# A change to a kernel

A Trainium2 kernel in Tile. Each change is traced through the code before it is run; then its result is given, and at the end why.

## The inputs

From the reference program:

~~~python
D_MODEL = 1024
BATCH = 1
SEQ = 1024
DEPTH = 1
SB_HEADS = 8
SB_HEAD_DIM = 64
MLA_HEADS = 8
QK_NOPE_DIM = 64
QK_ROPE_DIM = 32
V_HEAD_DIM = 64
Q_LORA_RANK = 256
KV_LORA_RANK = 128
SB_WIDTH = SB_HEADS * SB_HEAD_DIM
MLA_WIDTH = MLA_HEADS * V_HEAD_DIM
D_MIX = SB_WIDTH + MLA_WIDTH
IN_COLS = 3 * SB_WIDTH + Q_LORA_RANK + KV_LORA_RANK + QK_ROPE_DIM
D_FF = 2816
CONV_WIDTH = 3
PLE_DIM = 256
Q_BLOCK = 128
ROPE_THETA = 10000.0
NORM_EPS = 1e-6
MAX_POS_OFFSET = 4096
kernel_name = 'hybrid_stickbreak_mla_block'
_drawn_inputs = setup_inputs
def setup_inputs(seed: int = 0) -> dict:
    key = jax.random.key(seed)
    ks = jax.random.split(key, 24)
    f32 = jnp.float32
    def normal(k, shape, scale):
        return jax.random.normal(k, shape, f32) * scale
    def gain(k, shape):
        return 1.0 + 0.05 * jax.random.normal(k, shape, f32)
    L = DEPTH
    x = normal(ks[0], (BATCH, SEQ, D_MODEL), 1.0)
    p = normal(ks[1], (DEPTH, BATCH, SEQ, PLE_DIM), 1.0)
    offsets = jax.random.randint(ks[2], (BATCH, 1), 0, MAX_POS_OFFSET, dtype=jnp.int32)
    positions = offsets + jnp.arange(SEQ, dtype=jnp.int32)[None, :]
    return {
        'x': x,
        'p': p,
        'positions': positions,
        'w_in': normal(ks[3], (L, D_MODEL, IN_COLS), D_MODEL ** -0.5),
        'g_pre_mix': gain(ks[4], (L, D_MODEL)),
        'g_q_lat': gain(ks[5], (L, Q_LORA_RANK)),
        'w_q_up': normal(ks[6], (L, Q_LORA_RANK, MLA_HEADS * (QK_NOPE_DIM + QK_ROPE_DIM)), Q_LORA_RANK ** -0.5),
        'g_kv_lat': gain(ks[7], (L, KV_LORA_RANK)),
        'w_kv_up': normal(ks[8], (L, KV_LORA_RANK, MLA_HEADS * (QK_NOPE_DIM + V_HEAD_DIM)), KV_LORA_RANK ** -0.5),
        'g_grp_sb': gain(ks[9], (L, SB_WIDTH)),
        'g_grp_mla': gain(ks[10], (L, MLA_WIDTH)),
        'w_o': normal(ks[11], (L, D_MIX, D_MODEL), D_MIX ** -0.5),
        'g_post_mix': gain(ks[12], (L, D_MODEL)),
        'g_pre_ffn': gain(ks[13], (L, D_MODEL)),
        'w_up': normal(ks[14], (L, D_MODEL, 2 * D_FF), D_MODEL ** -0.5),
        'conv_w': normal(ks[15], (L, CONV_WIDTH, 2 * D_FF), CONV_WIDTH ** -0.5),
        'conv_b': normal(ks[16], (L, 2 * D_FF), 0.01),
        'w_down': normal(ks[17], (L, D_FF, D_MODEL), D_FF ** -0.5),
        'g_post_ffn': gain(ks[18], (L, D_MODEL)),
        'w_ple': normal(ks[19], (L, PLE_DIM, D_MODEL), PLE_DIM ** -0.5),
        'g_ple_gate': gain(ks[20], (L, D_MODEL)),
        'w_ple_gate': normal(ks[21], (L, D_MODEL, D_MODEL), D_MODEL ** -0.5),
        'b_ple_gate': normal(ks[22], (L, D_MODEL), 0.01),
        'g_post_ple': gain(ks[23], (L, D_MODEL)),
    }
def setup_inputs(seed=0):
    import zlib
    import numpy as np
    out = dict(_drawn_inputs(seed))
    spreads = {}
    factors = {'conv_b': 7.687, 'g_ple_gate': 6.068, 'b_ple_gate': 64.0}
    for name, (base, spread) in spreads.items():
        noise = np.random.default_rng([zlib.crc32(name.encode()), seed]).standard_normal(out[name].shape)
        drawn = base * np.exp(spread * noise) if base else spread * noise
        out[name] = __import__('jax').numpy.asarray(drawn.astype(out[name].dtype))
    for name, factor in factors.items():
        out[name] = (out[name] * factor).astype(out[name].dtype)
    return out
~~~

## The kernel

This version passes the check below. Parts that the changes do not touch are left out, as marked.

~~~python
import math
from contextlib import ExitStack
import concourse.bass as bass
import concourse.tile as tile
from concourse import mybir
from concourse.masks import make_identity
from concourse._compat import with_exitstack
F32 = mybir.dt.float32
F32R = mybir.dt.float32r
I32 = mybir.dt.int32
AF = mybir.ActivationFunctionType
ALU = mybir.AluOpType
AX = mybir.AxisListType
BF16 = mybir.dt.bfloat16
PSUM = bass.MemoryType.PSUM
P = 128
S = 1024
D = 1024
NT = 8
NK = 8
H = 512
HD = 64
DFF = 2816
NCH = DFF // P
EPS = 1e-6
NEG = -1.0e30
QL = 256
KVL = 128
ROPE = 32
LAT = QL + KVL + ROPE
QW = 96
MLA_SCALE = 96.0 ** -0.5
SB_RATE = 0.75
ML_RATE = (1.2, 0.8)
WO_RATE = (0.6, 0.6, 2.5)
AHEAD = 0.9
EMB_RATE = 1.0
LATER = (500, 0, 0, 2000)
NORM_GROUPS = (((0, 1), (2, 3)), ((0, 1, 2, 3),))
NORM_ACT = ((1, 3), ())
@with_exitstack
def tile_hybrid_block(ctx: ExitStack, tc: tile.TileContext, a: dict, out: bass.AP):
    nc = tc.nc
    act, dve, pool, pe, sp = nc.scalar, nc.vector, nc.gpsimd, nc.tensor, nc.sync
    const = ctx.enter_context(tc.tile_pool(name="const", bufs=1))
    stage = ctx.enter_context(tc.tile_pool(name="stage", bufs=1))
    dram = ctx.enter_context(tc.tile_pool(name="dram", bufs=1, space=bass.MemoryType.DRAM))
    o_dram = dram.tile([8, P, S], F32, name="o_dram")
    x1_dram = dram.tile([NT, P, D], F32, name="x1_dram")
    e_dram = dram.tile([NT, P, D], F32, name="e_dram")
    lat_dram = dram.tile([P, NT, LAT], F32, name="lat_dram")
    q_dram = dram.tile([4, P, NT, 2 * QW], F32, name="q_dram")
    k_dram = dram.tile([4, P, S], F32, name="k_dram")
    kr_dram = dram.tile([ROPE, S], F32, name="kr_dram")
    v_dram = dram.tile([P, NT, H], F32, name="v_dram")
    n0_dram = [dram.tile([2, P, H], F32, name=f"n0_dram{j}") for j in range(4)]
    p1_dram, u_dram = ([dram.tile([P, H], F32, name=f"{x}_dram{c}") for c in range(NCH)]
                       for x in ("p1", "u"))
    f_dram = [dram.tile([P, S], F32, name=f"f_dram{c}") for c in range(NCH)]
    ident = const.tile([P, P], F32, name="ident")
    make_identity(nc, ident)
    ident_r = const.tile([P, P], F32R, name="ident_r")
    ones_r = const.tile([P, 2], F32R, name="ones_r")
    mask_sb = const.tile([P, P], F32R, name="mask_sb")
    mask_ml = const.tile([P, P], F32R, name="mask_ml")
    one_f = const.tile([P, 2], F32, name="one_f")
# ... lines 67 to 69 left out
    def load_const(name, shape, dt=F32):
        t = const.tile(shape, dt, name="c_" + name)
        pool.dma_start(t, a[name])
        return t
    uid = [0]
    def nm(s):
        uid[0] += 1
        return f"{s}_{uid[0]}"
    def split(h, l, src, gain=None, on_pool=False):
        if gain is None:
            act.copy(h, src)
            (pool if on_pool else dve).tensor_tensor(l, src, h, ALU.subtract)
        else:
            act.activation(h, src, AF.Copy, scale=gain)
            dve.scalar_tensor_tensor(l, src, gain, h, ALU.mult, ALU.subtract)
    def load_w(src, width=512):
        w = stage.tile([P, 512], F32, tag="ws", name=nm("ws"), bufs=3)
        dst = w[:, :width]
        if len(src.shape) == 3:
            dst = dst.rearrange("p (a b) -> p a b", a=src.shape[1])
        sp.dma_start(dst, src)
        return w
    def split_w(src, width=512, gain=None, on_pool=False, where=None):
        w = load_w(src, width)
        wh = (where or stage).tile([P, 512], F32R, tag="wh", name=nm("wh"), bufs=4)
        wl = (where or stage).tile([P, 512], F32R, tag="wl", name=nm("wl"), bufs=4)
        split(wh[:, :width], wl[:, :width], w[:, :width], gain, on_pool)
        return wh, wl
    def mm3(ps, lh, ll, rh, rl, start, stop):
        pe.matmul(ps, lh, rh, start=start, stop=False)
        pe.matmul(ps, lh, rl, start=False, stop=False)
        pe.matmul(ps, ll, rh, start=False, stop=stop)
    def rstd_dve(small, ssq, count, n, tag, bufs=None):
        m = small.tile([P, n], F32, tag=tag + "m", name=nm(tag), bufs=bufs)
        y = small.tile([P, n], I32, tag=tag + "r", name=nm(tag), bufs=bufs)
        t = small.tile([P, n], F32, tag=tag + "t", name=nm(tag), bufs=bufs)
        dve.tensor_scalar(m, ssq, 1.0 / count, EPS, ALU.mult, ALU.add)
        dve.tensor_scalar(y, m.bitcast(I32), -0.5, float(0x5F3759DF), ALU.mult, ALU.add)
        y = y.bitcast(F32)
        for _ in range(3):
            if n == 1:
                dve.scalar_tensor_tensor(t, y, m, y, ALU.mult, ALU.mult)
            else:
                dve.tensor_tensor(t, y, y, ALU.mult)
                dve.tensor_tensor(t, t, m, ALU.mult)
            dve.tensor_scalar(t, t, -0.5, 1.5, ALU.mult, ALU.add)
            dve.tensor_tensor(y, y, t, ALU.mult)
        return y
    def rotate(eng, p_, x1, x2, cs, sn, shape):
        t = [p_.tile([P] + shape, F32, tag=f"rt{i}", name=nm("rt")) for i in range(2)]
        eng.tensor_tensor(t[0], x1, sn, ALU.mult)
        eng.tensor_tensor(t[1], x2, sn, ALU.mult)
        eng.tensor_tensor(x1, x1, cs, ALU.mult)
        eng.tensor_tensor(x2, x2, cs, ALU.mult)
        eng.tensor_tensor(x1, x1, t[1], ALU.subtract)
        eng.tensor_tensor(x2, x2, t[0], ALU.add)
    cos_t = const.tile([P, NT, 16], F32, name="cos_t")
    sin_t = const.tile([P, NT, 16], F32, name="sin_t")
    class Fill:
        def __init__(self):
            self.gens = []
            self.credit = 0.0
            self.free = True
        def add(self, g, later=0):
            self.gens.append((g, later))
        def one(self):
            g, later = self.gens[0]
            tc.cur_priority += later
            try:
                r = next(g)
                self.free = r is not None
                if r == "wait":
                    self.credit = 0.0
            except StopIteration:
                self.gens.pop(0)
                self.free = True
            tc.cur_priority -= later
        def step(self, amount=1.0):
            self.credit = self.credit + amount if self.gens else 0.0
            while self.credit >= 1.0 and self.gens:
                self.credit -= 1.0
                self.one()
        def settle(self):
            while self.gens and not self.free:
                self.one()
            self.credit = 0.0
        def drain(self):
            while self.gens:
                self.one()
            self.credit = 0.0
    fill = Fill()
    prepare = Fill()
    now = {}
    def bank():
        return now["bank"]()
    def tmp(dt=F32):
        return now["tmp"](dt)
    big_a = ctx.enter_context(tc.tile_pool(name="big_a", bufs=2, reuse_waits="tile"))
    sb_scope = ExitStack()
    scope_b = ExitStack()
    big_b = scope_b.enter_context(tc.tile_pool(name="big_b", bufs=2, reuse_waits="tile"))
    ata = sb_scope.enter_context(tc.tile_pool(name="attn_a", bufs=1, side="right",
                                              reuse_waits="tile"))
    hTh = [p_.tile([P, 4, S], F32R, tag="b", name=nm("hTh")) for p_ in (big_a, big_b)]
    hTl = [p_.tile([P, 4, S], F32R, tag="b", name=nm("hTl")) for p_ in (big_a, big_b)]
    def sb_tiles(c):
        ks = [ata.tile([P, S], F32R, tag=tag, name=nm(tag), bufs=2) for tag in ("ka", "kb")]
        vt = [ata.tile([P, NT, P], F32R, tag="v", name=nm("v"), bufs=3) for _ in range(2)]
        return {"c": c, "k": ks, "v": vt}
    def w_in_block(ci, k4):
        return a["w_in"][ci, :, k4 * 4:k4 * 4 + 4, :]
    def project(ci, consume, ths=(0, 1), ws=None):
        ws = ws or [split_w(w_in_block(ci, k4)) for k4 in range(2)]
        for th in ths:
# ... lines 184 to 195 left out
    def to_q(tiles):
        def consume(th, ps):
            if th == 0:
                tiles["q"] = (tile4("qa", 2), tile4("qb", 2))
                tiles["qz"] = [[high_q[e][(2 * tiles["c"] + g) % 3] for g in range(2)]
                               for e in range(2)]
            sl = slice(th * H, th * H + H)
            for e in range(2):
                q, z = tiles["q"][e], tiles["qz"][e][th]
                split(z[hs[e], :], q[hs[e], sl], ps[hs[e], :])
                act.copy(q[hs[1 - e], sl], ps[hs[e], :])
        return consume
    def to_k(tiles):
        def consume(th, ps):
            sl = slice(th * H, th * H + H)
            for e in range(2):
                k = tiles["k"][e]
                split(k[hs[e], sl], k[hs[1 - e], sl], ps[hs[e], :])
        return consume
    def to_v(tiles):
        def consume(th, ps):
            vr = ata.tile([P, H], F32, tag="vt", name=nm("vt"), bufs=2)
            act.copy(vr, ps)
            p2 = bank()
            for j in range(4):
                pe.transpose(p2[:, j * P:(j + 1) * P], vr[:, j * P:(j + 1) * P], ident)
            pv = p2.rearrange("p (j e d) -> p j e d", j=4, e=2)
            js = slice(th * 4, th * 4 + 4)
            for e in range(2):
                vt = tiles["v"][e]
                split(vt[:, js, 0:HD], vt[:, js, HD:2 * HD], pv[:, :, e, :])
        return consume
    pairs = [sb_tiles(0)]
    with tc.tile_pool(name="pre", bufs=1) as pre, \
            tc.tile_pool(name="prep", bufs=8, space=PSUM, reuse_waits="tile") as prep:
        def pbank(tag, bufs):
            return prep.tile([P, H], F32, tag=tag, name=nm("pm"), bufs=bufs)
        now["bank"] = lambda: pbank("mm", 5)
        xs = []
        def load_x(ts):
            for t in ts:
                xt = pre.tile([P, D], F32, tag="xt", name=nm("xt"), bufs=6)
                sp.dma_start(xt, a["x"][t * P:(t + 1) * P, :])
                xs.append(xt)
        load_x(range(4))
        first = [load_w(w_in_block(4, 0)), load_w(w_in_block(4, 1)), load_w(w_in_block(8, 0))]
        load_x(range(4, 6))
        g_pre_mix = load_const("g_pre_mix", [P, NK])
        posi = pre.tile([P, NT], I32, name="posi")
        pool.dma_start(posi, a["positions"])
        invf = pre.tile([P, 16], F32, name="invf")
# ... lines 247 to 252 left out
        for op_, dst in ((ALU.is_gt, mask_sb), (ALU.is_ge, mask_ml)):
            mf = pre.tile([P, P], F32, name=nm("mf"))
# ... lines 255 to 258 left out
        def normed(th):
            for ts in NORM_GROUPS[th]:
                n = len(ts)
                ssq = pre.tile([P, n], F32, tag=f"ssq{n}", name=nm("ssq"), bufs=2)
                for i, t in enumerate(ts):
                    junk = pre.tile([P, D], BF16, tag="junk", name=nm("junk"), bufs=1)
# ... lines 265 to 280 left out
        def split_of(w):
            wh = stage.tile([P, 512], F32R, tag="wh", name=nm("wh"), bufs=4)
            wl = stage.tile([P, 512], F32R, tag="wl", name=nm("wl"), bufs=4)
            split(wh, wl, w, None, True)
            return wh, wl
        posf = pre.tile([P, NT], F32, name="posf")
        ang = pre.tile([P, NT, 16], F32, name="ang")
        MAGIC = 12582912.0
# ... lines 289 to 297 left out
        def rotary():
# ... lines 299 to 301 left out
            for dst, off in ((sin_t, 0.0), (cos_t, 0.25)):
                kk = pre.tile([P, NT, 16], F32, tag="kk", name=nm("kk"), bufs=1)
                rr = pre.tile([P, NT, 16], F32, tag="rr", name=nm("rr"), bufs=1)
# ... lines 305 to 308 left out
                for c in parts:
                    pr = pre.tile([P, NT, 16], F32, tag="pr", name=nm("pr"), bufs=1)
# ... lines 311 to 317 left out
        wlh = pre.tile([P, NK, LAT], F32R, name="wlh")
        wll = pre.tile([P, NK, LAT], F32R, name="wll")
        lat = pre.tile([P, NT, LAT], F32, name="lat")
        def latents(th):
            ts = slice(th * 4, th * 4 + 4)
            lss = pre.tile([P, 4, 2], F32, tag="lss", name=nm("lss"), bufs=2)
            for j in range(4):
# ... lines 325 to 331 left out
                j2 = pre.tile([P, QL], BF16, tag="j2", name=nm("j2"), bufs=1)
# ... lines 333 to 352 left out
        for _ in project(4, to_k(pairs[0]), (0,), kws):
            pass
        for _ in project(8, to_v(pairs[0]), (0,), vws):
# ... lines 356 to 364 left out
        for _ in project(4, to_k(pairs[0]), (1,), kws):
            pass
        for _ in project(8, to_v(pairs[0]), (1,), vws):
            pass
    atb = sb_scope.enter_context(tc.tile_pool(name="attn_b", bufs=1, side="right",
                                              reuse_waits="tile"))
    def tile4(tag, bufs):
        return atb.tile([P, S], F32R, tag=tag, name=nm(tag), bufs=bufs)
    def pieces(n):
        return [(0, n)] if n <= H else [(0, n // 2), (n // 2, n)]
    def masked(dst, mask):
        pe.matmul(dst[:, -P:], ident_r, mask, start=False, stop=True)
    def weighted_sum(u, p_, ptr, pav, rate):
        g, w, v = u["g"], u["w"], u["v"]
        av = pav.tile([P, H], F32, tag="av", name=nm("av"))
        last = 4 * g + 3
        def transposed(j):
            tr = one_bank(ptr, "tr")
            for i in range(max(4 * g, j), last + 1):
                c = (i - 4 * g) * P
                pe.transpose(tr[:, c:c + P], w[i][:, j * P:(j + 1) * P], ident)
            return tr
        nxt = transposed(0)
        for j in range(last + 1):
            lo = max(0, j - 4 * g) * P
            tr = nxt
            th = p_.tile([P, H], F32R, tag="th", name=nm("th"), bufs=2)
            tl = p_.tile([P, H], F32R, tag="tl", name=nm("tl"), bufs=2)
# ... lines 393 to 400 left out
        t_ = p_.tile([HD, H], F32, tag="tl", name=nm("tmp"), bufs=2)
# ... lines 402 to 413 left out
        def start(u):
            u["pre"](u)
            return softmax(u)
        for _ in start(units[0]):
# ... lines 418 to 431 left out
    def psum(name, bufs, side="left"):
        cm = tc.tile_pool(name=name, bufs=bufs, space=PSUM, side=side, reuse_waits="tile")
        return cm, cm.__enter__()
    def one_bank(pool_, tag):
        return pool_.tile([P, H], F32, tag=tag, name=nm(tag))
    def cycle(makers):
        n = [0]
        def make():
            n[0] += 1
            return makers[(n[0] - 1) % len(makers)]()
        return make
    ptr = ctx.enter_context(tc.tile_pool(name="ptr", bufs=2, space=PSUM, reuse_waits="tile"))
    pav = ctx.enter_context(tc.tile_pool(name="pav", bufs=1, space=PSUM, reuse_waits="tile"))
    ppj = ctx.enter_context(tc.tile_pool(name="ppj", bufs=1, space=PSUM, reuse_waits="tile"))
    x_cm, px = psum("px", 2)
    y_cm, py = psum("py", 2, "right")
    now["bank"] = cycle([lambda: one_bank(ppj, "pj")] + [lambda: one_bank(px, "pj")] * 2)
    now["tmp"] = lambda dt: atb.tile([P, H], dt, tag="lt", name=nm("lt"), bufs=4)
    def latent_t(j, th, lh, ll):
        src = tmp().rearrange("p (t c) -> p t c", t=4)
        sp.dma_start(src, lat_dram[:, th * 4:th * 4 + 4, j * P:(j + 1) * P])
        ps = bank()
        for t in range(4):
            pe.transpose(ps[:, t * P:(t + 1) * P], src[:, t], ident)
        split(lh, ll, ps)
    def mla_prepare(kv_only):
        if kv_only:
# ... lines 459 to 465 left out
            zs = big_a.tile([P, 4, H], F32R, tag="b", name="lkv")
# ... lines 467 to 497 left out
        for th in range(2):
# ... lines 499 to 503 left out
        for th in range(2):
            ls = lq[th]
            for t in range(4):
                qt = atb.tile([P, 8, QW], F32, tag="qt", name=nm("qt"), bufs=2)
                qf = qt.rearrange("p a b -> p (a b)")
                for i in range(2):
                    ps = bank()
                    for k in range(2):
                        lh = ls[k][:, t * P:(t + 1) * P]
                        ll = ls[k][:, H + t * P:H + (t + 1) * P]
                        mm3(ps[:, :384], lh, ll, wq[i][k][0][:, :384],
                            wq[i][k][1][:, :384], k == 0, k == 1)
                    act.copy(qf[:, i * 384:(i + 1) * 384], ps[:, :384])
                    yield
                tt = th * 4 + t
# ... lines 519 to 523 left out
    high_q = [[atb.tile([P, H], F32R, name=f"qz{e}{i}") for i in range(3)] for e in range(2)]
# ... lines 525 to 528 left out
        for _ in z:
            pass
    kcs = []
    for i in range(2):
        kc = atb.tile([P, S + 1], F32, tag="kc", name=f"kc{i}", bufs=2)
# ... lines 534 to 536 left out
    def sb_softmax(u):
        g, w = u["g"], u["w"]
        z = u["tiles"]
        q, qz, k = z["q"][u["e"]], z["qz"][u["e"]][g], z["k"][u["e"]]
        for i in range(4 * g, 4 * g + 4):
# ... lines 542 to 546 left out
            for c0, c1 in pieces(n):
                sc = one_bank(py, "sc")[:, :c1 - c0]
                pe.matmul(sc, qz[:, zs], k[:, c0:c1], start=True, stop=False)
                pe.matmul(sc, q[:, qs], k[:, c0:c1], start=False, stop=c1 < n)
                if c1 == n:
# ... lines 552 to 557 left out
            dve.tensor_tensor(w[i], w[i], kc[:, S - n + 1:S + 1], ALU.mult)
            fill.step(SB_RATE)
            yield
    units = []
    def sb_pre(u):
        c, g, e = u["c"], u["g"], u["e"]
        if e == 0 and g == 0:
            fill.drain()
            sb_pre.o = atb.tile([P, S], F32, tag="o", name=nm("o"), bufs=1)
            if c < 3:
                z = sb_tiles(c + 1)
                pairs.append(z)
                for ci, f_ in ((c + 5, to_k), (c + 9, to_v), (c + 1, to_q)):
                    fill.add(project(ci, f_(z)), LATER[0])
            else:
                fill.add(mla_prepare(True), LATER[0])
        u["tiles"] = pairs[c]
        u["v"] = lambda j: pairs[c]["v"][e][:, j, :]
        u["out"] = sb_pre.o
        u["o"] = sb_pre.o[hs[e], g * H:(g + 1) * H]
        u["w"] = {i: atb.tile([P, (i + 1) * P], F32, tag=f"w{i}", name=nm(f"w{i}"))
                  for i in range(4 * g, 4 * g + 4)}
    for c in range(4):
        for e in range(2):
            for g in range(2):
                units.append({"c": c, "e": e, "g": g, "pre": sb_pre})
        units[-1]["post"] = lambda u: pool.dma_start(o_dram[u["c"]], u["out"])
    run_units(units, sb_softmax, atb, ptr, pav, (SB_RATE, SB_RATE))
    fill.drain()
    scope_b.close()
    x_cm.__exit__(None, None, None)
    mq_cm = tc.tile_pool(name="mla_q", bufs=1, reuse_waits="tile")
    mq = mq_cm.__enter__()
    x_cm, px = psum("px2", 1)
    now["bank"] = lambda: one_bank(ppj, "pj")
    sb_scope.close()
    shared = tc.tile_pool(name="shared", bufs=1, side="right", reuse_waits="tile")
    sh = shared.__enter__()
    def gain_row(name):
        t = sh.tile([P, D], F32, tag="gb", name=nm(name), bufs=2)
        sp.dma_start(t, a[name].to_broadcast([P, D]))
        return t
    def halves(p_):
        return [p_.tile([P, NK, H], F32R, tag="b", name=nm("bh")) for _ in range(2)]
    def group_ssq(src, sq, s, ps):
        act.activation(sq, src, AF.Square)
        dve.tensor_reduce(s[0], sq.rearrange("p c t -> p t c"), AX.X, ALU.add)
        split(s[1], s[2], s[0])
        pe.matmul(ps[:, :2], s[1], ones_r, start=True, stop=False)
        pe.matmul(ps[:, :2], s[2], ones_r, start=False, stop=True)
    def o_tile(c0, t):
        src = tmp().rearrange("p (c t) -> p c t", c=4)
        sp.dma_start(src, o_dram[c0:c0 + 4, :, t * P:(t + 1) * P].rearrange("c p t -> p c t"))
        return src
    def group_rstd(c0, ts):
        n = len(ts)
        ssm = sh.tile([P, n], F32, tag=f"ssm{n}", name=nm("ssm"))
        for j, t in enumerate(ts):
            src = o_tile(c0, t)
            sq = tmp().rearrange("p (c t) -> p c t", c=4)
            s_ = [sh.tile([P, P], dt, tag=f"s{i}", name=nm("s"))
                  for i, dt in enumerate((F32, F32R, F32R))]
            ps = bank()
            group_ssq(src, sq, s_, ps)
            dve.tensor_copy(ssm[:, j:j + 1], ps[:, 0:1])
            yield True
        return rstd_dve(sh, ssm, 512, n, f"rg{n}")
    def group_product(c0, ts, consume):
        for dh in range(2):
            ds_ = slice(dh * 512, dh * 512 + 512)
            wo = [split_w(a["w_o"][(c0 + c) * P:(c0 + c + 1) * P, ds_], 512,
                          g_grp[:, c0 + c:c0 + c + 1], where=now.get("wo")) for c in range(4)]
            yield True
            for j, t in enumerate(ts):
                src = o_tile(c0, t)
                oh = tmp(F32R).rearrange("p (c t) -> p c t", c=4)
                ol = tmp(F32R).rearrange("p (c t) -> p c t", c=4)
                act.copy(oh, src)
                pool.tensor_tensor(ol, src, oh, ALU.subtract)
                yield True
                ps = bank()
                for c in range(4):
                    pe.matmul(ps, oh[:, c], wo[c][0], start=c == 0, stop=False)
                    pe.matmul(ps, oh[:, c], wo[c][1], start=False, stop=False)
                yield
                for c in range(4):
                    pe.matmul(ps, ol[:, c], wo[c][0], start=False, stop=c == 3)
                consume(j, t, ds_, dh, ps)
                yield True
    def out_proj_sb(th, rows):
        ts = range(th * 4, th * 4 + 4)
        rsb = yield from group_rstd(0, ts)
        def consume(j, t, ds_, dh, ps):
            act.activation(rows[j][:, ds_], ps, AF.Copy, scale=rsb[:, j:j + 1])
        yield from group_product(0, ts, consume)
    def out_proj_mla(th, rows, h2):
        ts = range(th * 4, th * 4 + 4)
        rm = yield from group_rstd(4, ts)
        def consume(j, t, ds_, dh, ps):
            r = rows[j][:, ds_]
            dve.scalar_tensor_tensor(r, ps, rm[:, j:j + 1], r, ALU.mult, ALU.add)
        yield from group_product(4, ts, consume)
        hd_ = (slice(0, H), slice(H, D))
        def rstd_rows():
            ssq = sh.tile([P, 4], F32, tag="ssq", name=nm("ssq"), bufs=2)
            for j in range(4):
                junk = tmp().bitcast(BF16)
                act.activation(junk, rows[j], AF.Square, accum_out=ssq[:, j:j + 1])
            return rstd_dve(sh, ssq, D, 4, "rn", 2)
        r = rstd_rows()
        for j, t in enumerate(ts):
            dve.scalar_tensor_tensor(rows[j], rows[j], r[:, j:j + 1], g_post_mix, ALU.mult,
                                     ALU.mult)
            for h_ in hd_:
                xt = tmp()
                sp.dma_start(xt, a["x"][t * P:(t + 1) * P, h_])
                pool.tensor_tensor(rows[j][:, h_], rows[j][:, h_], xt, ALU.add)
            pool.dma_start(x1_dram[t], rows[j])
            yield "chain"
        r = rstd_rows()
        for j in range(4):
            for k4, h_ in enumerate(hd_):
                n = tmp()
                dve.scalar_tensor_tensor(n, rows[j][:, h_], r[:, j:j + 1], g_pre_ffn[:, h_],
                                         ALU.mult, ALU.mult)
                ps = bank() if th == 0 else one_bank(ptr, "tr")
                for k in range(4):
                    pe.transpose(ps[:, k * P:(k + 1) * P], n[:, k * P:(k + 1) * P], ident)
                if th == 0:
                    raw = tmp()
                    act.copy(raw, ps)
                    pool.dma_start(n0_dram[j][k4], raw)
                    d = [z[:, k4 * 4:k4 * 4 + 4, j * P:(j + 1) * P] for z in h2]
                    split(d[0], d[1], ps.rearrange("p (k t) -> p k t", k=4))
                    yield "chain"
                elif k4 == 0:
                    ps0 = ps
                else:
                    yield from combined(j, ps0, ps, h2)
    def combined(j, b12, b22, ts_):
        def out(i, src, on_pool=False):
            d = [z[:, :, j * P:(j + 1) * P] for z in ts_[i]]
            split(d[0], d[1], src.rearrange("p (k t) -> p k t", k=4), None, on_pool)
        def raw(k4):
            t = tmp()
            sp.dma_start(t, n0_dram[j][k4])
            return t
        b11 = raw(0)
        t1 = tmp()
        dve.tensor_tensor(t1, b12, b11, ALU.subtract)
        s22 = tmp()
        act.copy(s22, b22)
        t2 = tmp()
        pool.tensor_tensor(t2, s22, t1, ALU.subtract)
        t3 = tmp()
        dve.tensor_tensor(t3, s22, b12, ALU.subtract)
        out("t1", t1, True)
        yield "chain"
        out("t3", t3)
        b21 = raw(1)
        t4 = tmp()
        pool.tensor_tensor(t4, b21, t2, ALU.subtract)
        out("t2", t2)
        out("b22", b22)
        yield "chain"
        out("t4", t4, True)
        yield "chain"
    def embed(th, z):
        wple = [[split_w(a["w_ple"][k * P:(k + 1) * P, i * 512:(i + 1) * 512])
                 for k in range(2)] for i in range(2)]
        pt = []
        for i in range(2):
            t0 = th * H + i * 256
            pt.append(tmp().rearrange("p (t d) -> p t d", t=2))
            sp.dma_start(pt[i], a["p"][t0:t0 + 256, :].rearrange("(t p) d -> p t d", p=P))
        for j in range(2):
            ps = bank()
# ... lines 735 to 737 left out
            split(z[2 * j], z[2 * j + 1], ps)
        yield True
        for t in range(4):
            tk = slice(t * P, t * P + P)
            for i in range(2):
                ps = bank()
                for k in range(2):
                    mm3(ps, z[2 * k][:, tk], z[2 * k + 1][:, tk], wple[i][k][0],
                        wple[i][k][1], k == 0, k == 1)
                es = tmp()
                act.copy(es, ps)
                pool.dma_start(e_dram[th * 4 + t, :, i * 512:(i + 1) * 512], es)
                yield True
    def embed_early():
        z = big_a.tile([P, 4, H], F32R, tag="b", name="pe")
        yield from embed(0, [z[:, i] for i in range(4)])
    def embed_late():
        yield from embed(1, [sh.tile([P, H], F32R, tag=x, name=nm("pe"), bufs=b)
                             for x, b in (("uf", 3),) * 3 + (("t2", 6),)])
    def by_turns(a_, b_, rate):
        credit = 0.0
        for r in a_:
            credit += rate if r == "chain" else 0.0
            yield r
            while credit >= 1.0:
                credit -= 1.0
                yield next(b_, True)
        yield from b_
    def up_block(v, c, k4):
        return a["w_up"][v * NCH + c, :, k4 * 4:k4 * 4 + 4, :]
    def up_product(ps, w, b, start):
        for k in range(4):
            ks = slice(k * P, k * P + P)
            pe.matmul(ps, w[0][:, ks], b[0][:, k], start=start and k == 0, stop=False,
                      skip_group_check=not start)
            pe.matmul(ps, w[0][:, ks], b[1][:, k], start=False, stop=False,
                      skip_group_check=not start)
        yield
        for k in range(4):
            ks = slice(k * P, k * P + P)
            pe.matmul(ps, w[1][:, ks], b[0][:, k], start=False, stop=k == 3,
                      skip_group_check=not start)
    def up_sums(raw, s):
        a21, a22, a11 = (raw(1, 0), raw(1, 1), raw(0, 0))
        pool.tensor_tensor(s[0], a21, a22, ALU.add)
        pool.tensor_tensor(s[1], s[0], a11, ALU.subtract)
        pool.tensor_tensor(s[2], a11, a21, ALU.subtract)
        return (s[1], False), (s[0], False), (s[2], True), (a22, True)
    def up_sum_4(raw, s1, dst):
        pool.tensor_tensor(dst, raw(0, 1), s1, ALU.subtract)
        return ((dst, True),)
    def first_up_sums():
        s = [now["wo"].tile([P, 512], F32, tag="wh", name=nm("s"), bufs=4) for _ in range(3)]
        raw = lambda v, k4: load_w(up_block(v, 0, k4))
        some = up_sums(raw, s)
        def splits(slots):
            last = sh.tile([P, H], F32, tag="uf", name=nm("uf"), bufs=3)
            res = []
            for src, on_pool in some + up_sum_4(raw, s[1], last):
                w = [stage.tile([P, 512], F32R, tag=x, name=nm(x), bufs=4)
                     for x in ("wh", "wl")] if len(res) < 4 else [z[:, 0] for z in slots]
                split(w[0], w[1], src, None, on_pool)
                res.append(w)
            return res
        return splits
    def up_first(h2):
        todo = [(c, k4) for c in range(NCH) for k4 in range(2)]
        ready = []
        for c in range(NCH):
            ps = now["up"]()
            for k4 in range(2):
                while len(ready) < 3 and todo:
                    ready.append(split_w(up_block(0, todo[0][0], todo.pop(0)[1])))
                b = [z[:, k4 * 4:k4 * 4 + 4] for z in h2]
                yield from up_product(ps, ready.pop(0), b, k4 == 0)
                t = sh.tile([P, H], F32, tag="uf", name=nm("uf"), bufs=3)
                act.copy(t, ps)
                pool.dma_start((p1_dram, u_dram)[k4][c], t)
                yield True if k4 else None
            if c == NCH - 4:
                now["splits"] = first_up_sums()
    with tc.tile_pool(name="mla", bufs=1, side="right", reuse_waits="tile") as ml:
        now["up"] = bank
        now["tmp"] = lambda dt: sh.tile([P, H], dt, tag="t2", name=nm("t2"), bufs=6)
        kts = [[(mq if i < 2 else ml).tile([P, S], F32R, name=nm("kt")) for _ in range(2)]
               for i in range(3)]
        turn = {}
        def mt(tag, shape, dt, bufs):
            i = turn.get(tag, 0)
            turn[tag] = (i + 1) % bufs
            p_ = mq if i < (2 if tag == "ld" else 1) else ml
            return p_.tile(shape, dt, tag=f"{tag}{i}", name=nm(tag))
# ... lines 830 to 832 left out
        def load_q(pr):
            g, c = pr // 4, pr % 4
            t = mt("qld", [P, 4, 2 * QW], F32, 2)
            sp.dma_start(t, q_dram[c, :, 4 * g:4 * g + 4, :])
            loads["q", pr] = t
        def load_k(pr):
            g, c = pr // 4, pr % 4
            n = (g + 1) * H
            for e in range(2):
                t = mt("ld", [P, S], F32, 3)
                sp.dma_start(t[:HD, :n], k_dram[c, e * HD:(e + 1) * HD, :n])
                if 2 * pr + e - 8 * g < 3:
                    sp.dma_start(t[HD:QW, :n], kr_dram[:, :n])
                loads["k", 2 * pr + e] = t
        def load_v(pr):
            g, c = pr // 4, pr % 4
            n = 4 * g + 4
            t = mt("ld", [P, NT, P], F32, 3)
            sp.dma_start(t[:, :n], v_dram[:, :n, c * P:(c + 1) * P])
            loads["v", pr] = t
        def make_k(n):
            t = loads.pop(("k", n))
            g = n // 8
            rows = QW if n - 8 * g < 3 else HD
            w = (g + 1) * H
            h, l = kts[n % 3]
            act.copy(h[:rows, :w], t[:rows, :w])
            yield
            pool.tensor_tensor(l[:rows, :w], t[:rows, :w], h[:rows, :w], ALU.subtract)
            yield
        def make_v(n):
            t = loads["v", n // 2]
            e, j = n % 2, 4 * (n // 8) + 4
            z = ml.tile([P, NT, P], F32R, tag="v", name=nm("v"), bufs=3)
            src = t[:, :j, e * HD:(e + 1) * HD]
            act.copy(z[:, :j, :HD], src)
            pool.tensor_tensor(z[:, :j, HD:], src, z[:, :j, :HD], ALU.subtract)
            vs_[n] = z
            yield
        def make_q(n):
            t = loads["q", n // 2]
            e = n % 2
            h, l = [mt("q" + x, [P, H], F32R, 2) for x in "hl"]
            ps = ptr.tile([P, H], F32, tag="tr", name=nm("tr"))
            for i in range(4):
                pe.transpose(ps[:QW, i * P:(i + 1) * P], t[:, i, e * QW:(e + 1) * QW], ident)
            act.activation(h[:QW], ps[:QW, :], AF.Copy, scale=MLA_SCALE)
            dve.scalar_tensor_tensor(l[:QW], ps[:QW, :], MLA_SCALE, h[:QW], ALU.mult,
                                     ALU.subtract)
            qs_[n] = (h, l)
            yield
        def ml_pre(u):
# ... lines 885 to 887 left out
            if e == 0:
                ml_pre.o = ml.tile([P, H], F32, tag="o", name=nm("o"), bufs=2)
# ... lines 890 to 901 left out
            u["k"], u["q"] = kts[n % 3], qs_[n]
            u["v"] = lambda j: vs_[n][:, j, :]
            u["out"] = ml_pre.o
            u["o"] = ml_pre.o[hs[e], :]
            g = u["g"]
            first = n == 0
            u["w"] = {i: (mq if first else ml).tile([P, (i + 1) * P], F32, tag=f"w{i % 4}",
                                                    name=nm(f"w{i}"), bufs=1 if first else 2)
                      for i in range(4 * g, 4 * g + 4)}
            if n == 8:
# ... lines 912 to 915 left out
        whole = lambda p_: p_.tile([P, 2, H], F32, tag="sc2", name=nm("sc"))
        part = lambda: one_bank(py, "sc").rearrange("p (a b) -> p a b", a=1)
        score = (cycle([part, part, lambda: whole(px)]),
                 cycle([lambda: whole(px), lambda: whole(py_[0])]))
        def ml_softmax(u):
            g, w = u["g"], u["w"]
            (qh, ql), (kh, kl) = u["q"], u["k"]
            sm = stage.tile([P, 4], F32, tag="sm", name=nm("sm"), bufs=2)
            for i in range(4 * g, 4 * g + 4):
# ... lines 925 to 928 left out
                for m, (c0, c1) in enumerate(ps):
                    dst = sc[:, m, :c1 - c0]
                    pe.matmul(dst, qh[:QW, qs], kh[:QW, c0:c1], start=True, stop=False)
                    pe.matmul(dst, qh[:QW, qs], kl[:QW, c0:c1], start=False, stop=False)
                    pe.matmul(dst, ql[:QW, qs], kh[:QW, c0:c1], start=False, stop=c1 < n)
# ... lines 934 to 937 left out
                mx = stage.tile([P, 1], F32, tag="mx", name=nm("mx"), bufs=4)
                dve.tensor_reduce(mx, al, AX.XY, ALU.max, negate=True)
                act.activation(w[i].rearrange("p (a b) -> p a b", a=np_), al, AF.Exp, bias=mx,
                               accum_out=sm[:, i % 4:i % 4 + 1])
                prepare.step()
                fill.step(ML_RATE[g])
                yield
            rs = stage.tile([P, 4], F32, tag="rs", name=nm("rs"), bufs=2)
            dve.reciprocal(rs, sm)
            u["rs"] = [stage.tile([P, 4], F32R, tag="rs" + x, name=nm("rs"), bufs=2) for x in "hl"]
            dve.tensor_copy(u["rs"][0], rs)
            dve.tensor_tensor(u["rs"][1], rs, u["rs"][0], ALU.subtract)
        h2 = []
        def ml_post(u):
            if u["e"] == 1:
                g = u["g"]
                pool.dma_start(o_dram[4 + u["c"] // 2, :, g * H:(g + 1) * H], u["out"])
            if u["n"] == 7:
                h2.append(halves(big_a))
                fill.add(by_turns(out_proj_mla(0, rows0, h2[0]),
                                  embed_late(), EMB_RATE), LATER[2])
                fill.add(up_first(h2[0]), LATER[3])
        load_k(0)
        load_q(0)
# ... lines 962 to 967 left out
        rows0 = [sh.tile([P, D], F32, tag="s4", name=nm("row"), bufs=4) for _ in range(4)]
        fill.add(out_proj_sb(0, rows0), LATER[1])
        fill.add(embed_early(), LATER[1])
        units = [{"n": n, "c": n % 8, "e": n % 2, "g": n // 8, "pre": ml_pre, "post": ml_post}
                 for n in range(16)]
        run_units(units, ml_softmax, ml, ptr, pav, ML_RATE)
        fill.settle()
    mq_cm.__exit__(None, None, None)
    x_cm.__exit__(None, None, None)
    y_cm[0].__exit__(None, None, None)
    px = ctx.enter_context(tc.tile_pool(name="px3", bufs=2, space=PSUM, reuse_waits="tile"))
    py = ctx.enter_context(tc.tile_pool(name="py3", bufs=2, space=PSUM, side="right",
                                        reuse_waits="tile"))
    now["bank"] = cycle([lambda: one_bank(py, "mm"), lambda: one_bank(pav, "av"),
                         lambda: one_bank(ppj, "pj")])
    now["up"] = cycle([lambda: one_bank(px, "mm"), lambda: one_bank(px, "mm"),
                       lambda: one_bank(py, "mm")])
    tp_cm = tc.tile_pool(name="tp", bufs=1, reuse_waits="tile")
    tp = tp_cm.__enter__()
    tb = {i: [tp.tile([P, 4, H], F32R, name=i + x) for x in "hl"]
          for i in ("t1", "t2", "t3", "t4", "b22")}
    with tc.tile_pool(name="wo", bufs=1, side="right", reuse_waits="tile") as wo_:
        now["wo"] = wo_
        rows1 = [sh.tile([P, D], F32, tag="s4", name=nm("row"), bufs=4) for _ in range(4)]
        for _ in out_proj_sb(1, rows1):
            fill.step(WO_RATE[0])
        for r in out_proj_mla(1, rows1, tb):
            fill.step(WO_RATE[1 + (r == "chain")])
        fill.drain()
        slots = [big_a.tile([P, NK, H], F32R, tag="b", name=nm("ws")) for _ in range(2)]
        ready = now["splits"](slots)
    now["bank"] = cycle([lambda: one_bank(px, "mm"), lambda: one_bank(py, "mm"),
                         lambda: one_bank(pav, "av"), lambda: one_bank(px, "mm"),
                         lambda: one_bank(py, "mm"), lambda: one_bank(ppj, "pj")])
    shared.__exit__(None, None, None)
    with tc.tile_pool(name="up", bufs=1, side="right", reuse_waits="tile") as up:
        turn = [1]
        def up_split(src, on_pool):
            i = turn[0] % NK
            turn[0] += 1
            w = [z[:, i] for z in slots]
            split(w[0], w[1], src, None, on_pool)
            return w
        def up_tile(tag, n, bufs):
            return up.tile([P, n], F32, tag=tag, name=nm(tag), bufs=bufs)
        def up_weights():
            for c in range(1, NCH):
                def raw(v, k4):
                    t = up_tile("wr", 512, 6)
                    sp.dma_start(t.rearrange("p (a b) -> p a b", a=4), up_block(v, c, k4))
                    return t
                s = [up_tile("s", 512, 4) for _ in range(4)]
                for src, on_pool in up_sums(raw, s) + up_sum_4(raw, s[1], s[3]):
                    yield up_split(src, on_pool)
        def conv(v, c, u):
            y = up_tile(f"y{v}", S, 2)
            ci = v * NCH + c
            act.activation(y, u, AF.Identity, bias=conv_b[:, ci:ci + 1], scale=conv_w[:, ci, 2:3])
            for d in (1, 2):
                dve.scalar_tensor_tensor(y[:, d:], u[:, :S - d], conv_w[:, ci, 2 - d:3 - d],
                                         y[:, d:], ALU.mult, ALU.add)
            return y
        weights = up_weights()
        ready.append(next(weights))
        for c in range(NCH):
            p1 = up_tile("p1", H, 2)
            sp.dma_start(p1, p1_dram[c])
            u = [up_tile(f"u{v}", S, 2) for v in range(2)]
            sp.dma_start(u[0][:, :H], u_dram[c])
            py_, pz_ = bank(), bank()
            q = [up_tile(f"q{i}", H, 2) for i in range(2)]
            def times(ps, b, start=False):
                for _ in up_product(ps, ready.pop(0), tb[b], start):
                    pass
                ready.extend(w for w in [next(weights, None)] if w)
            times(py_, "t2", True)
            dve.tensor_tensor(q[0], p1, py_, ALU.add)
            times(pz_, "t1", True)
            times(py_, "t3")
            dve.tensor_tensor(q[1], p1, py_, ALU.add)
            dve.tensor_tensor(u[1][:, H:], q[1], pz_, ALU.add)
            times(py_, "t4")
            dve.tensor_tensor(u[1][:, :H], p1, py_, ALU.add)
            times(pz_, "b22")
            dve.tensor_tensor(u[0][:, H:], q[0], pz_, ALU.add)
            y = [conv(v, c, u[v]) for v in range(2)]
# ... lines 1054 to 1057 left out
    big_c = ctx.enter_context(tc.tile_pool(name="big_c", bufs=2, reuse_waits="tile"))
    rp = ctx.enter_context(tc.tile_pool(name="rows", bufs=1, reuse_waits="tile"))
    def bcast(name):
        t = rg.tile([P, D], F32, tag="gb", name=nm(name), bufs=3)
        sp.dma_start(t, a[name].to_broadcast([P, D]))
        return t
    def row_tile(s="row"):
        return rp.tile([P, D], F32, tag="row", name=nm(s), bufs=4)
    def xl_tile(src, n=D):
        t = rp.tile([P, n], F32, tag="xl", name=nm("xl"), bufs=4)
        sp.dma_start(t, src)
        return t
    def row_rstd(src):
        ssq = rp.tile([P, 1], F32, tag="ssq", name=nm("ssq"), bufs=4)
        junk = rp.tile([P, D], BF16, tag="junk", name=nm("junk"), bufs=1)
        act.activation(junk, src, AF.Square, accum_out=ssq)
        return rstd_dve(rp, ssq, D, 1, "rn", 4)
    def norm_transposed(row, t, dst):
        r = row_rstd(row)
        xs_ = rp.tile([P, D], F32, tag="xs", name=nm("xs"), bufs=2)
        dve.tensor_scalar(xs_, row, r, None, ALU.mult)
        for k4 in range(2):
            ps = one_bank(ptr, "tr")
            for k in range(4):
                kk = k4 * 4 + k
                pe.transpose(ps[:, k * P:(k + 1) * P], xs_[:, kk * P:(kk + 1) * P], ident)
            d = [z[:, k4 * 4:k4 * 4 + 4, t * P:(t + 1) * P] for z in dst]
            split(d[0], d[1], ps.rearrange("p (k t) -> p k t", k=4))
    def residual(row, xt, gain, dst):
        r = row_rstd(row)
        dve.scalar_tensor_tensor(row, row, r, gain, ALU.mult, ALU.mult)
        dve.tensor_tensor(row, row, xt, ALU.add)
        pool.dma_start(dst, row)
    below = tc.tile_pool(name="below", bufs=1, side="right", reuse_waits="tile")
    below.__enter__().tile([P, 11 * S + H], F32, name="below")
    fpool = tc.tile_pool(name="fp", bufs=1, side="right", reuse_waits="tile")
    fp = fpool.__enter__()
    rg = ctx.enter_context(tc.tile_pool(name="gains", bufs=1, reuse_waits="tile"))
    late = {}
    def ffn_down(th):
        rows = [row_tile("fd") for _ in range(4)]
        for dh in range(2):
            ds_ = slice(dh * 512, dh * 512 + 512)
            banks = [bank() for _ in range(4)]
            for c in range(NCH):
                wh, wl = split_w(a["w_down"][c * P:(c + 1) * P, ds_])
                fh = fp.tile([P, H], F32R, tag="fh", name=nm("fh"), bufs=2)
                fl = fp.tile([P, H], F32R, tag="fl", name=nm("fl"), bufs=2)
                fr = fp.tile([P, H], F32, tag="fr", name=nm("fr"), bufs=4)
                sp.dma_start(fr, f_dram[c][:, th * H:th * H + H])
                split(fh, fl, fr)
                for t in range(4):
                    tk = slice(t * P, t * P + P)
                    mm3(banks[t], fh[:, tk], fl[:, tk], wh, wl, c == 0, c == NCH - 1)
                fill.step(0.4)
            for t in range(4):
                if t % 2:
                    act.copy(rows[t][:, ds_], banks[t])
                else:
                    dve.tensor_copy(rows[t][:, ds_], banks[t])
# ... lines 1118 to 1120 left out
        def finish():
            for t in range(4):
                xt = xl_tile(x1_dram[th * 4 + t])
                residual(rows[t], xt, late["g"], x1_dram[th * 4 + t])
                yield
                norm_transposed(rows[t], t, nt)
                yield
# ... lines 1128 to 1134 left out
    gp = ctx.enter_context(tc.tile_pool(name="gp", bufs=1, side="right", reuse_waits="tile"))
    wg = {}
    def gate_weights():
        for dh in range(2):
            for k in range(NK):
# ... lines 1140 to 1142 left out
                else:
                    w = stage.tile([P, 512], F32, tag="ws", name=nm("ws"), bufs=3)
                    sp.dma_start(w, src)
                    wh = gp.tile([P, 512], F32R, tag=f"gh{dh}{k}", name=nm("gh"))
                    wl = gp.tile([P, 512], F32R, tag=f"gl{dh}{k}", name=nm("gl"))
# ... lines 1148 to 1151 left out
    for t in range(NT):
# ... lines 1153 to 1158 left out
        ssq = rp.tile([P, 4], F32, tag="sqs", name=nm("sqs"), bufs=2)
        for n, (c0, c1) in enumerate(zip(cuts, cuts[1:])):
# ... lines 1161 to 1174 left out
            junk = rp.tile([P, H], BF16, tag="jnk", name=nm("junk"), bufs=1)
# ... lines 1176 to 1186 left out
def kernel(**inputs):
# ... lines 1188 to 1191 left out
    def cols(w, n):
        k = w.shape[0] // P
        return np.ascontiguousarray(w.reshape(k, P, n, P).transpose(2, 1, 0, 3))
    def per_part(v):
        return np.ascontiguousarray(v.reshape(-1, P).T)
# ... lines 1197 to 1230 left out
    for name, v in arrays.items():
        v = np.ascontiguousarray(v)
        feed["in_" + name] = v
        aps[name] = nc.dram_tensor("in_" + name, v.shape, mybir.dt.from_np(v.dtype),
                                   kind="ExternalInput").ap()
    out = nc.dram_tensor("out_0_dram", (S, D), F32, kind="ExternalOutput").ap()
# ... lines 1237 to 1241 left out
~~~

## The check

Each version is built for the chip and then run in the instruction-level simulator with its race detector on. The run must end, and the outputs must be finite and agree with the reference within bounds. A version can fail by a data race, a semaphore race, a deadlock, NaN or inf, wrong values, a read of memory that it has not written, or a refusal by the build. The simulator fills memory that was never written with NaN and refuses most reads of bytes that still belong to an earlier tile. Tile gives a tile its slot at its first write; tiles of one tag take their slots in the order in which the code first writes them, while other ready work may be reordered; a deadlock over slots is found when the kernel is built. The race detector takes semaphore waits and drains, with what follows from them, as order. Queue order serves between TensorE's matmuls and transposes, except in the row-tile case below; on another engine it does not order a compute instruction's write after an earlier compute instruction's read, whatever the distance. It also counts as data races, when nothing orders them, two engines on one PSUM bank and 32-partition quadrant, reads included; two matmuls from different row tiles of one tiling mode into one bank and quadrant; and two Pool instructions in which different Q7 cores both read or both write the same 16 partitions, the cores being counted from each operand's start partition. A wait on an engine's compute instruction covers its earlier compute instructions. Most reads of SBUF or PSUM bytes last written under another tensor's name are refused, padding included.

## Change 1, to the kernel above

~~~diff
--- before.py
+++ after.py
@@ -32,7 +32,7 @@
 MLA_SCALE = 96.0 ** -0.5
 SB_RATE = 0.75
 ML_RATE = (1.2, 0.8)
-WO_RATE = (0.6, 0.6, 2.5)
+WO_RATE = (0.5, 2.0)
 AHEAD = 0.9
 EMB_RATE = 1.0
 LATER = (500, 0, 0, 2000)
@@ -53,7 +53,6 @@
     k_dram = dram.tile([4, P, S], F32, name="k_dram")
     kr_dram = dram.tile([ROPE, S], F32, name="kr_dram")
     v_dram = dram.tile([P, NT, H], F32, name="v_dram")
-    n0_dram = [dram.tile([2, P, H], F32, name=f"n0_dram{j}") for j in range(4)]
     p1_dram, u_dram = ([dram.tile([P, H], F32, name=f"{x}_dram{c}") for c in range(NCH)]
                        for x in ("p1", "u"))
     f_dram = [dram.tile([P, S], F32, name=f"f_dram{c}") for c in range(NCH)]
@@ -620,7 +619,7 @@
             ps = bank()
             group_ssq(src, sq, s_, ps)
             dve.tensor_copy(ssm[:, j:j + 1], ps[:, 0:1])
-            yield True
+            yield "chain"
         return rstd_dve(sh, ssm, 512, n, f"rg{n}")
     def group_product(c0, ts, consume):
         for dh in range(2):
@@ -657,6 +656,8 @@
             r = rows[j][:, ds_]
             dve.scalar_tensor_tensor(r, ps, rm[:, j:j + 1], r, ALU.mult, ALU.add)
         yield from group_product(4, ts, consume)
+        if th == 1:
+            now["splits"] = first_up_sums()
         hd_ = (slice(0, H), slice(H, D))
         def rstd_rows():
             ssq = sh.tile([P, 4], F32, tag="ssq", name=nm("ssq"), bufs=2)
@@ -684,23 +685,21 @@
                 for k in range(4):
                     pe.transpose(ps[:, k * P:(k + 1) * P], n[:, k * P:(k + 1) * P], ident)
                 if th == 0:
-                    raw = tmp()
-                    act.copy(raw, ps)
-                    pool.dma_start(n0_dram[j][k4], raw)
                     d = [z[:, k4 * 4:k4 * 4 + 4, j * P:(j + 1) * P] for z in h2]
                     split(d[0], d[1], ps.rearrange("p (k t) -> p k t", k=4))
                     yield "chain"
                 elif k4 == 0:
                     ps0 = ps
                 else:
-                    yield from combined(j, ps0, ps, h2)
-    def combined(j, b12, b22, ts_):
+                    yield from combined(j, ps0, ps, *h2)
+    def combined(j, b12, b22, first, ts_):
         def out(i, src, on_pool=False):
             d = [z[:, :, j * P:(j + 1) * P] for z in ts_[i]]
             split(d[0], d[1], src.rearrange("p (k t) -> p k t", k=4), None, on_pool)
         def raw(k4):
             t = tmp()
-            sp.dma_start(t, n0_dram[j][k4])
+            d = [z[:, k4 * 4:k4 * 4 + 4, j * P:(j + 1) * P] for z in first]
+            pool.tensor_tensor(t.rearrange("p (k t) -> p k t", k=4), d[0], d[1], ALU.add)
             return t
         b11 = raw(0)
         t1 = tmp()
@@ -787,8 +786,15 @@
         pool.tensor_tensor(dst, raw(0, 1), s1, ALU.subtract)
         return ((dst, True),)
     def first_up_sums():
-        s = [now["wo"].tile([P, 512], F32, tag="wh", name=nm("s"), bufs=4) for _ in range(3)]
-        raw = lambda v, k4: load_w(up_block(v, 0, k4))
+        def kept(tag):
+            return now["wo"].tile([P, 512], F32, tag=tag, name=nm("s"), bufs=4)
+        def raw(v, k4):
+            if (v, k4) != (1, 1):
+                return load_w(up_block(v, 0, k4))
+            w = kept("wh")
+            sp.dma_start(w.rearrange("p (a b) -> p a b", a=4), up_block(v, 0, k4))
+            return w
+        s = [kept("wl") for _ in range(3)]
         some = up_sums(raw, s)
         def splits(slots):
             last = sh.tile([P, H], F32, tag="uf", name=nm("uf"), bufs=3)
@@ -814,8 +820,6 @@
                 act.copy(t, ps)
                 pool.dma_start((p1_dram, u_dram)[k4][c], t)
                 yield True if k4 else None
-            if c == NCH - 4:
-                now["splits"] = first_up_sums()
     with tc.tile_pool(name="mla", bufs=1, side="right", reuse_waits="tile") as ml:
         now["up"] = bank
         now["tmp"] = lambda dt: sh.tile([P, H], dt, tag="t2", name=nm("t2"), bufs=6)
@@ -989,10 +993,10 @@
     with tc.tile_pool(name="wo", bufs=1, side="right", reuse_waits="tile") as wo_:
         now["wo"] = wo_
         rows1 = [sh.tile([P, D], F32, tag="s4", name=nm("row"), bufs=4) for _ in range(4)]
-        for _ in out_proj_sb(1, rows1):
-            fill.step(WO_RATE[0])
-        for r in out_proj_mla(1, rows1, tb):
-            fill.step(WO_RATE[1 + (r == "chain")])
+        for r in out_proj_sb(1, rows1):
+            fill.step(WO_RATE[r == "chain"])
+        for r in out_proj_mla(1, rows1, (h2[0], tb)):
+            fill.step(WO_RATE[r == "chain"])
         fill.drain()
         slots = [big_a.tile([P, NK, H], F32R, tag="b", name=nm("ws")) for _ in range(2)]
         ready = now["splits"](slots)
~~~

### Trace

**Step 1. The hunks.**
- `WO_RATE` goes from three entries to two.
- `n0_dram` is no longer declared.
- `group_rstd` yields `"chain"` instead of `True`; it is shared by `out_proj_sb` and `out_proj_mla`, for both values of `th`.
- `out_proj_mla` calls `first_up_sums()` after its last `group_product`, when `th == 1`.
- The `th == 0` path loses the `raw` tile (tag `t2`), its copy and its DMA.
- `combined` gains `first`; its `raw` adds two F32R slices of `h2[0]` on Pool into a `t2` tile.
- `first_up_sums` puts its sums in pool `wo` tag `wl`, and block (1,1) in pool `wo` tag `wh`.
- `up_first` loses its call to `first_up_sums`.
- The two final loops index `WO_RATE[r == "chain"]`, and the second passes `(h2[0], tb)`.

**Step 2. `WO_RATE`.** All printed uses are in the two loops, with a bool index of 0 or 1 into two entries. No index is out of range.

**Step 3. `n0_dram`.** The writer `pool.dma_start(n0_dram[j][k4], raw)` and the reader `sp.dma_start(t, n0_dram[j][k4])` are both removed. No printed line names it any more.

**Step 4. Who listens to the new `"chain"`?** There are three consumers. `Fill.one` computes `r is not None`, so `"chain"` counts like `True`. The final loops only select a rate. The third is `by_turns(out_proj_mla(0, rows0, h2[0]), embed_late(), EMB_RATE)`, whose line is `credit += rate if r == "chain" else 0.0`, with `EMB_RATE = 1.0`. Each chain yield of `out_proj_mla(0)` therefore pulls one item from `embed_late`.

Before the change, the first chain yield came after `yield from group_product(4, ts, consume)`, in the residual loop. Now `rm = yield from group_rstd(4, ts)` yields it four times, for `j = 0..3`, before `group_product` begins.

**Step 5. What do those four items do?** `embed` item 1 builds `wple` by `split_w` for `i` in 0..1 and `k` in 0..1. No `where` is given, so this is four `wh` and four `wl` tiles in `stage`, each tag with `bufs=4`, hence every slot. It then transposes into `z` and yields. Items 2, 3 and 4 are (t=0,i=0), (t=0,i=1) and (t=1,i=0). Still to be traced are (1,1), (2,0), (2,1), (3,0) and (3,1), five matmul groups. They read all four `wple[i][k]` pairs, so none of the eight slots can be released before them.

**Step 6. What comes next in code order?** `group_product(4, ts, ...)` with `dh=0` runs `split_w(a["w_o"]..., where=now.get("wo"))` four times. Which pool is this? `now["wo"] = wo_` is assigned only after the `mla` scope has closed. Can this point be reached earlier?

The generator is queued in `ml_post` at `n == 7`. Ahead of it are `out_proj_sb(0)`, with 4 + 2·(1+4·3) = 30 yields, and `embed_early`, with 9, so about 41 calls with the two endings. The printed softmax steps alone give 32·1.2 = 38.4 credits over units 0 to 7, then 32·0.8 = 25.6 over units 8 to 15. That leaves about 22 calls for this generator. The eight calls of four chains and four embed items are followed by the ninth, which enters `group_product`. Parts of `ml_softmax`, `weighted_sum` and `run_units` are left out; the latter two take a rate and may add calls, which would bring the point earlier. On the printed counts it falls inside the attention phase, where `now.get("wo")` is `None` and `where or stage` chooses `stage`.

**Step 7. Can the embed work run ahead and free the slots?** The new `stage` `wh` tile needs a slot held by `wple`. Other ready work may be reordered, so matmuls such as (t=3,i=0) might run first if their own resources were free. They write `ps = bank()`. In this phase the setting is `now["bank"] = lambda: one_bank(ppj, "pj")`, and `ppj` has `bufs=1`. Tiles of one tag are first written in code order.

During `group_product`, no yield is `"chain"`: they are `True`, `True`, `None`, `True`. `by_turns` thus advances embed no further. All eight `pj` tiles of `group_product`, four for each `dh`, precede the `pj` tile of embed item 5.

The circle is:
- `group_product`'s first `wh` write waits for a `wple` tile's release;
- that release waits for embed matmuls (1,1) to (3,1);
- those need `pj` tiles that come after `group_product`'s `pj` tile;
- that `pj` tile is first written by `pe.matmul(ps, oh[:, c], wo[c][0], ...)`, which needs the blocked `wh`.

Nothing breaks it. Both tags have fixed slot counts, and the `"pj"` cycle with `px` belonged to the earlier phase.

**Step 8. Does the old order show another outlet?** Formerly embed began after both `dh` passes, and `by_turns` finished `b_` before `up_first`, the next user of `stage` `wh`. There was no `stage` split between the first and last embed item. The new yield removes exactly that separation. Fewer calls in the phase could only help if `group_product` began after `now["wo"]` was set, and step 6 counts against that.

**Step 9. The `h2[0]` reads.** `d` slices are `[P, 4, P]`, matching `t.rearrange(...)` on `[P, 512]`. Both operands are in SBUF, so Pool may read them. `split` in the `th == 0` path writes every `j` and `k4`. `slots` takes the two `big_a` slots only after `combined` and the drain are traced, so Tile makes those writes wait for these readers. The sum h + l restores the fp32 value closely.

**Step 10. The moved `first_up_sums`.** The `kept("wh")` tile and three `kept("wl")` tiles come after the last `w_o` splits in `wo`, whose matmuls are already traced. The tags hold four slots of 2 KiB, as before. The two `ws` tiles are consumed at once by `up_sums`; block (1,1) is read in `splits`, still inside the `wo` scope. `raw(0, 1)` loads a fresh `ws`. No `stage` slot is pinned across `up_first`.

**Step 11. Weighing.** The `h2[0]` reads, the sums and the rates hold. The chain yield in `group_rstd` makes `embed_late` take all four `stage` `wh`/`wl` slots before the `w_o` splits of the same turn-taking generator, with the single `pj` slot closing the cycle. It does not depend on timing, only on code order, so the build should report a deadlock over slots before anything is simulated.

Verdict before the run: it deadlocks (chance of passing: 5 in 100).

### Result

The version deadlocked.

~~~text
DeadlockException: Deadlock detected!
Tile wh_1391_5736 (needed by I-5738, InstActivation from kernel.py::82) is waiting for a slot of tag 'wh' of pool 'stage' (bufs=4); all of that tag's slots are held by wh_1320_5490, wh_1323_5496, wh_1326_5502, wh_1329_5508.
Tile ws_1399_5752 (needed by I-5753, InstDMACopy from kernel.py::89) is waiting for a slot of tag 'ws' of pool 'stage' (bufs=3); all of that tag's slots are held by ws_1390_5734, ws_1393_5740, ws_1396_5746.
Tile t2_1452_5922 (needed by I-5924, InstTensorCopy from kernel.py::634) is waiting for a slot of tag 't2' of pool 'shared' (bufs=6); all of that tag's slots are held by pe_1318_5487, t2_1420_5795, t2_1421_5796, t2_1440_5872, t2_1441_5873, t2_1451_5920.
If the tiles on a line above must be live at the same time, raise bufs= for their tag or give some of them another tag.
  line 1241, in kernel: with tile.TileContext(nc, schedule_with_timeline_sim=True) as tc:
~~~

## Trying a fix

Steps 4 to 7 found it: wh_1391_5736 is the blocked stage split, and wh_1320_5490, wh_1323_5496, wh_1326_5502, wh_1329_5508 are embed_late's four weights. A repair can keep group_rstd's chain from by_turns, yet leave it for th 1; group_rstd can tell by ts[0].

~~~diff
--- before.py
+++ after.py
@@ -620,5 +620,5 @@
             group_ssq(src, sq, s_, ps)
             dve.tensor_copy(ssm[:, j:j + 1], ps[:, 0:1])
-            yield "chain"
+            yield "chain" if ts[0] else True
         return rstd_dve(sh, ssm, 512, n, f"rg{n}")
     def group_product(c0, ts, consume):
~~~

For th 0, ts[0] is 0, so embed_late again starts only after both passes of group_product, with no stage split between its items; for th 1 the final loops still see the chain. The risk is pacing: about 50 credits precede the first combined, and with some 22 earlier calls they exceed the roughly 52 that by_turns needs. The h2[0] reads and the kept sums run for the first time, but their slots appear to suffice. Chance of passing: 85 in 100.

The patched version passed the check.

The run confirms that the patched version passes the check, though it was not run on a chip. Hiding the `"chain"` for `th` 0 cures the fault and keeps the new rate for `th` 1. It gives up only the early start of `embed_late`, which could not be built. "roughly 52" is too low: 12 chain yields each add a call, so `by_turns` takes 54 and an ending. The 22 earlier calls rest on left-out lines.

## Why change 1 failed

The rule, from the code and the check, is that a `stage` slot frees only after its last reader, and tiles of one tag are first written in code order. While a generator holds all four `wh` slots across yields, another `stage` split traced between its items must wait for it. That deadlocks when its later items in turn need tiles that come, in the order of their tag, after a tile whose first write, or whose slot, waits on that split. Before the change, `group_rstd` yielded `True`, which earns no credit in `by_turns`, so `embed_late` started only after `group_product`.

On a chip. The build stops while the instructions are being ordered, so no program exists and nothing reaches a chip.

The trace in hindsight. The forecast was right, by the real cause. Steps 4 to 6 decided it, with the wait for `wple` in step 7.

Step 7 claims more than is shown in "All eight `pj` tiles of `group_product`, four for each `dh`". By step 6's own count of about 22 calls, 14 remain after the first eight. `dh=0` takes 13, so only its four banks are surely `pj`, and later ones may come from the `py`, `pav`, `ppj` cycle. By the same count embed item 5 is call 36, so its bank may come from that cycle too, and "those need `pj` tiles" is not shown either. Step 11's "the single `pj` slot closing the cycle" is not shown: the message lists `wh`, `ws` and `t2`, and the trace missed the order of the `t2` tiles: `t2_1452_5922`, needed by `act.copy(oh, src)`, waits while `pe_1318_5487` of `embed_late` holds a slot, and the later `es = tmp()` tiles come after it.

Step 6 rested on left-out lines of `run_units`, `ml_softmax` and `weighted_sum`. The message settles that `stage` was chosen. The patched version keeps the `h2[0]` reads and the moved `first_up_sums`, which closes steps 9 and 10 for the check.

To carry over. When a generator's yield value is changed, look at every consumer that compares it. If one then starts a second generator earlier, check which slots that generator holds across the first one's next tiles of the same tag.
